# A change to a kernel

A Trainium2 kernel in Tile for eight cores. Each change is traced through the code before it is run; then its result is given, and at the end why.

## The inputs

From the reference program:

~~~python
D_MODEL = 1024
BATCH = 1
SEQ = 256
DEPTH = 2
D_MIX = D_MODEL
LRU_WIDTH = D_MIX // 2
LRU_BLOCKS = 8
LRU_BLOCK_W = LRU_WIDTH // LRU_BLOCKS
LRU_C = 8.0
CONV_WIDTH = 4
CONV_PAD = (CONV_WIDTH // 2, CONV_WIDTH - 1 - CONV_WIDTH // 2)
N_HEADS = 8
N_KV_HEADS = 2
KV_GROUP = N_HEADS // N_KV_HEADS
HEAD_DIM = (D_MIX - LRU_WIDTH) // N_HEADS
ATT_WIDTH = N_HEADS * HEAD_DIM
KV_WIDTH = N_KV_HEADS * HEAD_DIM
WINDOW = 128
BLOCK = 128
N_BUCKETS = 32
MAX_DISTANCE = 128
D_FF = ((8 * D_MODEL // 3 + 255) // 256) * 256
FFN_RES = 0.5
EPS = 1e-6
NEG_INF = -1e30
D_IN = 2 * LRU_WIDTH + ATT_WIDTH + 2 * KV_WIDTH
SPLITS = (LRU_WIDTH, 2 * LRU_WIDTH, 2 * LRU_WIDTH + ATT_WIDTH, 2 * LRU_WIDTH + ATT_WIDTH + KV_WIDTH)
kernel_name = 'hymba_style_rglru_swa_macaron_encoder'
~~~

The reference program's inputs, by name, type and shape, before any split over the cores:

~~~text
x: bfloat16 [1, 256, 1024]
ffn1_norm: bfloat16 [2, 1024]
ffn1_w_gate: bfloat16 [2, 1024, 2816]
ffn1_w_up: bfloat16 [2, 1024, 2816]
ffn1_w_down: bfloat16 [2, 2816, 1024]
mix_norm: bfloat16 [2, 1024]
w_in: bfloat16 [2, 1024, 1792]
conv_w: bfloat16 [2, 4, 512]
conv_b: bfloat16 [2, 512]
lru_w_a: bfloat16 [2, 2, 8, 64, 64]
lru_b_a: bfloat16 [2, 2, 512]
lru_w_x: bfloat16 [2, 2, 8, 64, 64]
lru_b_x: bfloat16 [2, 2, 512]
lru_lambda: bfloat16 [2, 2, 512]
attn_sink: bfloat16 [2, 8]
rel_bias: bfloat16 [32, 8]
lru_out_norm: bfloat16 [2, 512]
attn_out_norm: bfloat16 [2, 512]
w_out: bfloat16 [2, 1024, 1024]
ffn2_norm: bfloat16 [2, 1024]
ffn2_w_gate: bfloat16 [2, 1024, 2816]
ffn2_w_up: bfloat16 [2, 1024, 2816]
ffn2_w_down: bfloat16 [2, 2816, 1024]
final_norm: bfloat16 [1024]
~~~

## The kernel

This version passes the check below.

~~~python
import math
import numpy as np
import ml_dtypes
from concourse import mybir, bass
AF = mybir.ActivationFunctionType
OP = mybir.AluOpType
BF = mybir.dt.bfloat16
F32 = mybir.dt.float32
AXX = mybir.AxisListType.X
ET = mybir.EngineType
CORES = ("core_a", "core_b", "hbm")
EPS = 1e-6
NEG = -1e30
def input_shard_spec():
    last2 = (None, CORES)
    last3 = (None, None, CORES)
    return {
        "ffn1_w_gate": last3, "ffn1_w_up": last3, "ffn1_w_down": last3,
        "ffn2_w_gate": last3, "ffn2_w_up": last3, "ffn2_w_down": last3,
        "w_out": last3,
        "mix_norm": last2, "ffn2_norm": last2, "final_norm": (CORES,),
        "conv_w": last3, "conv_b": last2,
        "lru_w_a": (None, None, CORES, None, None), "lru_w_x": (None, None, CORES, None, None),
        "lru_b_a": last3, "lru_b_x": last3, "lru_lambda": last3,
        "attn_sink": last2, "rel_bias": last2,
    }
def bias_table():
    d = np.arange(512) - 255
    n = np.abs(d)
    nf = np.maximum(n, 1).astype(np.float32)
    large = 8 + (np.log(nf / np.float32(8)) / np.float32(math.log(16)) * np.float32(8)).astype(np.int32)
    large = np.minimum(large, 15)
    bucket = (d > 0).astype(np.int32) * 16 + np.where(n < 8, n, large)
    tab = np.zeros((33, 512), np.float32)
    ok = n <= 128
    tab[bucket[ok], np.arange(512)[ok]] = 1.0
    tab[32, ~ok] = NEG
    return tab.astype(ml_dtypes.bfloat16)
def kernel(tc, ins, outs):
    nc = tc.nc
    out = outs[0]
    GROUPS = [list(range(8))]
    V, S, P, T = nc.vector, nc.scalar, nc.gpsimd, nc.tensor
    tab_dram = nc.inline_tensor(bias_table(), name="bias_tab")
    skew = nc.dram_tensor("skew_scratch", [128, 512], BF)
    pid = nc.sync.partition_id()
    pcol = nc.sync.snap(pid * 64)
    kcol = nc.sync.snap((pid // 4) * 64)
    fcol = nc.sync.snap(pid * 128)
    with tc.sbuf_pool(name="const", bufs=1) as cp, tc.sbuf_pool(name="tmp", bufs=2) as tp, \
            tc.sbuf_pool(name="mix", bufs=1) as mp, \
            tc.psum_pool(name="psg", bufs=4) as pg4, \
            tc.psum_pool(name="psq", bufs=2) as pq2, tc.psum_pool(name="psd", bufs=2) as pd2, \
            tc.manual_schedule(engines={ET.PE, ET.Activation, ET.DVE, ET.Pool, ET.SP}):
        def ps(pool, dt=F32):
            return pool.tile([128, 512] if dt == F32 else [128, 1024], dt, name="ps", tag="ps")
        def ctile(shape, dt, name):
            return cp.tile(shape, dt, name=name)
        xd = {e: [ctile([128, 8, 128], BF, f"xd{e}_{n}") for n in range(2)] for e in (1, 2, 3, 4, 5, 6)}
        sd = {e: [ctile([128, 8, 1], F32, f"sd{e}_{n}") for n in range(2)] for e in (1, 2, 3, 4, 5, 6)}
        hd = {f: [ctile([128 if c < 2 else 96, 8, 128], BF, f"hd{f}_{n}_{c}") for n in range(2) for c in range(3)] for f in range(2)}
        yd = [ctile([128, 8, 256], BF, f"yd{l}") for l in range(2)]
        ysd = [ctile([128, 8, 4], F32, f"ysd{l}") for l in range(2)]
        shared = [t[:] for d in (xd, sd, hd) for v in d.values() for t in v] + [t[:] for t in yd + ysd]
        def dep(a, b):
            tc.add_manual_dep(a.ins, b.ins.name, mybir.DependencyInfo(mybir.DependencyClass.Sync, mybir.DependencyReason.DATA), reason="load window")
        def load(dst, src, after=None, eng=None):
            d = (eng or nc.sync).dma_start(out=dst, in_=src)
            if after is not None:
                dep(d, after)
        xf = ctile([128, 2, 1024], BF, "xf")
        g0row = ctile([8, 128], BF, "g0row")
        lamr = ctile([2, 128], BF, "lamr")
        rows = ctile([15, 128], BF, "rows")
        goro = ctile([16, 128], BF, "goro")
        brow = ctile([1, 2, 128], BF, "brow")
        mg = ctile([65, 2, 2, 5, 128], BF, "mg")
        frow = ctile([1, 128], BF, "frow")
        srow = ctile([1, 2], BF, "srow")
        rb = ctile([33, 1], BF, "rb")
        tab = ctile([33, 512], BF, "tab")
        wab = ctile([64, 2, 2, 128], BF, "wab")
        xo = ctile([128, 2, 128], BF, "xo")
        xin = ins["x"][0].rearrange("(n p) d -> p n d", p=128)
        V.memset(rows[:], 0.0)
        load(xf[:, 0, :], xin[:, 0, :])
        load(xf[:, 1, :], xin[:, 1, :])
        load(g0row[:], ins["ffn1_norm"][0].rearrange("(k p) -> k p", p=128))
        load(lamr[:].rearrange("l (d c) -> l d c", d=2), ins["lru_lambda"][:, :, :])
        small = [(rows[0:2, :], ins["mix_norm"][:, :]), (rows[2:4, :], ins["ffn2_norm"][:, :]),
                 (goro[:, 0:64], ins["attn_out_norm"].rearrange("l (r c) -> (l r) c", c=64)),
                 (goro[:, 64:128], ins["lru_out_norm"].rearrange("l (r c) -> (l r) c", c=64)),
                 (rows[5:6, 0:64], ins["conv_b"][0:1, :]), (rows[10:11, 0:64], ins["conv_b"][1:2, :]),
                 (rows[6:10, 0:64], ins["conv_w"][0]), (rows[11:15, 0:64], ins["conv_w"][1]),
                 (rb[0:32, :], ins["rel_bias"][:, :])]
        small2 = [(brow[:, :, 0:64], ins["conv_b"].rearrange("(o l) c -> o l c", o=1)),
                  (brow[:, :, 64:128], ins["conv_b"].rearrange("(o l) c -> o l c", o=1)),
                  (mg[64:65, :, 0, 0, :].rearrange("o l (d c) -> o l d c", d=2), ins["lru_b_a"].rearrange("(o l) d c -> o l d c", o=1)),
                  (mg[64:65, :, 1, 0, :].rearrange("o l (d c) -> o l d c", d=2), ins["lru_b_x"].rearrange("(o l) d c -> o l d c", o=1)),
                  (frow[:], ins["final_norm"].rearrange("(o f) -> o f", o=1)),
                  (srow[:], ins["attn_sink"].rearrange("l o -> o l"))]
        wgu, wd0, wd1 = {}, {}, {}
        for f in range(4):
            wgu[f] = ctile([128, 8, 2, 352], BF, f"wgu{f}")
            wd0[f] = ctile([128, 8, 256], BF, f"wd0{f}")
            wd1[f] = ctile([96, 8, 128], BF, f"wd1{f}")
        FN = [("ffn1", 0), ("ffn2", 0), ("ffn1", 1), ("ffn2", 1)]
        def load_gu1(f, k0, k1, j, after=None):
            pre, l = FN[f]
            nm = ("_w_gate", "_w_up")[j]
            load(wgu[f][:, k0:k1, j, :], ins[pre + nm][l].rearrange("(k p) f -> p k f", p=128)[:, k0:k1, :], after)
        def load_gu(f, k0, k1, after=None):
            for j in range(2):
                load_gu1(f, k0, k1, j, after)
        def load_d1(f, i, after=None):
            pre, l = FN[f]
            d = ins[pre + "_w_down"][l].rearrange("(r i) f -> r i f", r=8)
            r0 = i % 2 * 4
            if i < 2:
                load(wd0[f][:, r0:r0 + 4], d[r0:r0 + 4, 0:256, :].rearrange("r (p m) f -> p r (m f)", m=2), after)
            else:
                load(wd1[f][:, r0:r0 + 4], d[r0:r0 + 4, 256:352, :].rearrange("r p f -> p r f"), after)
        win = {l: ctile([128, 8, 5, 64], BF, f"win{l}") for l in range(2)}
        wo = {l: ctile([128, 8, 128], BF, f"wo{l}") for l in range(2)}
        def load_win(l, js, after=None):
            w = ins["w_in"][l]
            a = w[:, 0:1536].rearrange("(k p) (j c) -> p k j c", p=128, c=512)
            b = w[:, 1536:1792].rearrange("(k p) (j c) -> p k j c", p=128, c=128)
            for j in js:
                src = a[:, :, j, bass.ds(pcol, 64)] if j < 3 else b[:, :, j - 3, bass.ds(kcol, 64)]
                load(win[l][:, :, j, :], src, after)
        def load_wo(l, after=None):
            o = ins["w_out"][l]
            load(wo[l][64:128], o[0:512, :].rearrange("(r p) f -> p r f", p=64), after)
            load(wo[l][0:64], o[512:1024, :].rearrange("(r p) f -> p r f", p=64), after)
        load_gu(0, 0, 2)
        load_gu(0, 2, 5)
        load_gu(0, 5, 8)
        for i in range(4):
            load_d1(0, i)
        load(tab[:], tab_dram[:, :])
        load(xo[:], xin[:, :, bass.ds(fcol, 128)])
        load(rows[4:5, :], ins["ffn1_norm"][1:2, bass.ds(fcol, 128)])
        load(wab[:, 0].rearrange("c l (d j) -> c l d j", d=2), ins["lru_w_a"].rearrange("l d o c j -> (o c) l d j"))
        load(wab[:, 1].rearrange("c l (d j) -> c l d j", d=2), ins["lru_w_x"].rearrange("l d o c j -> (o c) l d j"))
        load_win(0, range(3))
        wrm = ctile([128, 512], BF, "wrm")
        V.memset(wrm[:], 0.0)
        ident_f = ctile([128, 128], F32, "ident_f")
        P.memset(ident_f[:], 0.0)
        P.affine_select(out=ident_f[:], in_=ident_f[:], compare_op=OP.not_equal, fill=1.0, base=0,
                        pattern=[[-1, 128]], channel_multiplier=1)
        ident = ctile([128, 128], BF, "ident")
        V.tensor_copy(ident[:], ident_f[:])
        ones_b = ctile([65, 256], BF, "ones_b")
        V.memset(ones_b[:], 1.0)
        one_c = ctile([128, 1], BF, "one_c")
        V.memset(one_c[:], 1.0)
        nhalf = ctile([128, 2], F32, "nhalf")
        V.memset(nhalf[:], -0.5)
        selF = ctile([128, 128], BF, "selF")
        selR = ctile([128, 128], BF, "selR")
        P.memset(selF[:], 0.0)
        P.memset(selR[:], 0.0)
        P.tensor_scalar(out=selF[0:64, 64:128], in0=ident[0:64, 0:64], scalar1=0.5, scalar2=1.0, op0=OP.mult, op1=OP.mult)
        P.tensor_scalar(out=selR[64:128, 64:128], in0=ident[64:128, 64:128], scalar1=0.5, scalar2=1.0, op0=OP.mult, op1=OP.mult)
        P.memset(rb[32:33, :], 1.0)
        xp = ctile([64, 259], BF, "xp")
        P.memset(xp[:], 0.0)
        for a in small + small2[:4]:
            load(*a, eng=nc.gpsimd)
        dact = ctile([1, 2], F32, "dact")
        V.memset(dact[:], 0.5)
        def preload(func):
            S.activation(out=dact[:, 1:2], in_=dact[:, 0:1], func=func)
        preload(AF.Exp)
        def warm(k, pool=None):
            pw = ps(pool or pq2)
            for i in range(k):
                T.matmul(pw[:], lhsT=wrm[:, 0:128], rhs=wrm[:], start=True, stop=True)
        warm(7)
        s_half = ctile([128, 2], F32, "s_half")
        s_neg = ctile([128, 2], F32, "s_neg")
        pgt = ps(pd2, BF)
        T.transpose(pgt[:, 8:10], lamr[:], ident[0:2, 0:2])
        T.transpose(pgt[:, 0:8], g0row[:], ident[0:8, 0:8])
        gl0 = ctile([128, 10], F32, "gl0")
        V.tensor_copy(gl0[:], pgt[:, 0:10])
        lam = gl0[:, 8:10]
        al = ctile([128, 2], F32, "al")
        ml = ctile([128, 2], F32, "ml")
        V.tensor_scalar(out=ml[:], in0=lam, scalar1=-1.0, scalar2=0.0, op0=OP.mult, op1=OP.max)
        V.scalar_tensor_tensor(out=al[:], in0=ml[:], scalar=2.0, in1=lam, op0=OP.mult, op1=OP.add)
        el = ctile([128, 2], F32, "el")
        S.activation(out=el[:], in_=al[:], func=AF.Exp, scale=-1.0)
        xT0 = ctile([128, 8, 2, 128], BF, "xT0")
        def xt0(k):
            px = ps(pd2 if k % 2 else pq2, BF)
            for n in range(2):
                T.transpose(px[:, n * 128:(n + 1) * 128], xf[:, n, k * 128:(k + 1) * 128], ident[:])
            src = px[:, 0:256].rearrange("p (n t) -> p n t", n=2)
            if k in (5, 7):
                S.activation(out=xT0[:, k], in_=src, func=AF.Copy, scale=gl0[:, k:k + 1])
            else:
                V.tensor_scalar(out=xT0[:, k], in0=src, scalar1=gl0[:, k:k + 1], scalar2=None, op0=OP.mult)
        rstd = {}
        def make_rstd(e, n, v):
            r = ctile([128, 1], F32, f"rstd{e}_{n}")
            P.tensor_tensor(out=r[:], in0=v[:], in1=nhalf[:, 0:1], op=OP.pow)
            rstd[e, n] = r
        junk, junk2 = (ctile([128, 1024], BF, f"junk{i}") for i in range(2))
        ss0 = [ctile([128, 1], F32, f"ss0{n}") for n in range(2)]
        def first_rstd():
            V.scalar_tensor_tensor(out=junk2[:], in0=xf[:, 1, :], scalar=1.0, in1=xf[:, 1, :], op0=OP.mult, op1=OP.mult, accum_out=ss0[1][:])
            for n in range(2):
                v = tp.tile([128, 1], F32, name="v")
                V.tensor_scalar(out=v[:], in0=ss0[n][:], scalar1=1.0 / 1024, scalar2=EPS, op0=OP.mult, op1=OP.add)
                make_rstd(0, n, v)
        col = ctile([128, 15], F32, "col")
        hg = ctile([128, 5], F32, "hg")
        gco = ctile([128, 16], BF, "gco")
        epsc = ctile([128, 1], F32, "epsc")
        V.memset(epsc[:], EPS)
        cdiag = ctile([64, 2, 4, 64], BF, "cdiag")
        gfin = ctile([128, 128], F32, "gfin")
        bias = ctile([128, 2, 258], BF, "bias")
        sinkc = ctile([128, 2], F32, "sinkc")
        GI = {1: 0, 2: 2, 3: 4, 4: 1, 5: 3}
        xres, xg = [None, None], [None, None]
        pcs = []
        def cols_mm():
            pc = ps(pd2, BF)
            pcs.append(pc)
            T.transpose(pc[:, 0:15], rows[:], ident[0:15, 0:15])
            T.transpose(pc[:, 272:288], goro[:], ident[0:16, 0:16])
            for n in range(2):
                T.transpose(pc[:, 16 + n * 128:144 + n * 128], xo[:, n, :], ident[:])
        def setup_cols():
            pc = pcs[0]
            V.tensor_copy(col[:], pc[:, 0:15])
            V.tensor_scalar(out=hg[:], in0=col[:, 0:5], scalar1=0.5, scalar2=None, op0=OP.mult)
            V.tensor_copy(gco[:], pc[:, 272:288])
            px = pc[:, 16:272]
            for n in range(2):
                xres[n] = tp.tile([128, 128], F32, name=f"xr{n}")
                V.tensor_copy(xres[n][:], px[:, n * 128:(n + 1) * 128])
        def taps(out, mat, c, n, eng):
            w = out.shape[-1]
            eng.tensor_tensor(out=out, in0=mat.unsqueeze(1).to_broadcast([64, n, w]), in1=col[0:64, c:c + n].unsqueeze(2).to_broadcast([64, n, w]), op=OP.mult)
        def setup_conv(l):
            taps(cdiag[:, l], ident[0:64, 0:64], 6 + 5 * l, 4, P)
            taps(mg[0:64, l, 0], wab[:, 0, l, :], 5 + 5 * l, 5, P)
        def setup_conv2(l, eng):
            taps(mg[0:64, l, 1], wab[:, 1, l, :], 5 + 5 * l, 5, eng)
        rbb = ctile([33, 128], BF, "rbb")
        bv = ctile([128, 512], BF, "bv")
        pbs = []
        def bias_row():
            V.tensor_copy(rbb[:], rb[:, 0:1].to_broadcast([33, 128]))
        def bias_mm():
            pb = ps(pd2)
            pbs.append(pb)
            T.matmul(pb[:], lhsT=rbb[:], rhs=tab[:], start=True, stop=True)
        def bias_out():
            S.activation(out=bv[:], in_=pbs[0][:], func=AF.Copy)
        def bias_skew(after):
            load(skew[:, :], bv[:], after)
            load(bias[:, :, 0:256], bass.AP(skew[:, :].tensor, 255, [[511, 128], [-128, 2], [1, 256]]))
        def set_sink(l):
            V.tensor_copy(bias[:, :, 256:257], sinkc[:, l:l + 1].to_broadcast([128, 2]).unsqueeze(2))
        def setup_rows():
            pb = ps(pq2)
            T.matmul(pb[:, 0:128], lhsT=ones_b[0:1, 0:128], rhs=frow[:], start=True, stop=True)
            T.matmul(pb[:, 128:130], lhsT=ones_b[0:1, 0:128], rhs=srow[:], start=True, stop=True)
            V.tensor_copy(gfin[:], pb[:, 0:128])
            V.tensor_copy(sinkc[:], pb[:, 128:130])
            set_sink(0)
        with tc.collective(replica_groups=GROUPS, shared_outs=shared, sems=64) as cc:
            used = [0]
            pend, late = [], []
            def flush():
                while pend:
                    pend.pop(0)()
            def bcast(dst, src, pat):
                i = used[0]
                used[0] += 1
                cc.remote_dma_broadcast_einops(dst, src, remote_sem=cc.sems[i], repeat=pat)
                cc.wait_inc(cc.sems[i], 16, acquire=[dst])
            def rr(e, n):
                if e == 0:
                    return
                v = tp.tile([128, 1], F32, name="v")
                jk = tp.tile([128, 8], F32, name="jk")
                V.tensor_scalar(out=jk[:], in0=sd[e][n][:, :, 0], scalar1=1.0 / 1024, scalar2=EPS,
                                op0=OP.mult, op1=OP.add, accum_out=v[:])
                make_rstd(e, n, v)
            pub, hooks = {}, {}
            def set_xg(e, n):
                if e in GI:
                    xg[n] = tp.tile([128, 128], F32, name=f"xg{n}")
                    P.tensor_scalar(out=xg[n][:], in0=xres[n][:], scalar1=col[:, GI[e]:GI[e] + 1], scalar2=1.0, op0=OP.mult, op1=OP.mult)
            def publish(e, n, p, half):
                xs = tp.tile([128, 128], BF, name="xs")
                g = (hg if half else col)[:, GI[e]:GI[e] + 1]
                xn = tp.tile([128, 128], F32, name=f"xr{n}")
                def total():
                    V.scalar_tensor_tensor(out=xn[:], in0=p, scalar=0.5 if half else 1.0, in1=xres[n][:], op0=OP.mult, op1=OP.add)
                    xres[n] = xn
                first = False
                if first:
                    total()
                pub[e, n] = V.scalar_tensor_tensor(out=xs[:], in0=p, scalar=g, in1=xg[n][:], op0=OP.mult, op1=OP.add)
                bcast(xd[e][n][:], xs[:], "R p t -> S p R t")
                if not first:
                    total()
                sq = tp.tile([128, 128], BF, name="sqx")
                S.activation(out=sq[:], in_=xn[:], func=AF.Square)
                def rest():
                    pss = ps(pq2)
                    T.matmul(pss[:, 0:1], lhsT=sq[:], rhs=one_c[:], start=True, stop=True)
                    ssc = tp.tile([128, 1], F32, name="ssc")
                    c = V.tensor_copy(ssc[:], pss[:, 0:1])
                    if (e, n) in hooks:
                        hooks[e, n](c)
                    bcast(sd[e][n][:], ssc[:].rearrange("p (o f) -> p o f", o=1)[:, 0, :], "R p f -> S p R f")
                    set_xg(e + 1, n)
                return rest
            def publish_final(n, p):
                xn = tp.tile([128, 128], F32, name=f"xr{n}")
                V.scalar_tensor_tensor(out=xn[:], in0=p, scalar=0.5, in1=xtok[n][:], op0=OP.mult, op1=OP.add)
                ssc = tp.tile([128, 1], F32, name="ssc")
                jq = tp.tile([128, 128], BF, name="jq")
                S.activation(out=jq[:], in_=xn[:], func=AF.Square, accum_out=ssc[:])
                xs = tp.tile([128, 128], BF, name="xs")
                V.tensor_tensor(out=xs[:], in0=xn[:], in1=gfin[:], op=OP.mult)
                bcast(sd[6][n][:], ssc[:].rearrange("p (o f) -> p o f", o=1)[:, 0, :], "R p f -> S p R f")
                bcast(xd[6][n][:], xs[:], "R p t -> S p R t")
            xtok = {}
            def make_xtok():
                for n in range(2):
                    pt = ps(pq2)
                    T.transpose(pt[:, 0:128], xres[n][:], ident_f[:])
                    xtok[n] = ctile([128, 128], F32, f"xtok{n}")
                    S.activation(out=xtok[n][:], in_=pt[:, 0:128], func=AF.Copy)
            def xT(e, n, k):
                return xT0[:, k, n, :] if e == 0 else xd[e][n][:, k, :]
            def ffn(f, e, early=None, last=None, gap=None):
                w = wgu[f]
                tokmaj = f == 3
                pm, hh = {}, {}
                WD = (128, 128, 96)
                def reg(n, c):
                    if e > 0:
                        return pm[n, c][:, 0:2 * WD[c]]
                    p = pm[n, c % 2]
                    return p[:, 0:256] if c < 2 else p[:, 256:448]
                def mm(n, c, k):
                    rhs = w[:, k, :, 256:352] if c == 2 else w[:, k, :, c:256:2]
                    T.matmul(reg(n, c), lhsT=xT(e, n, k), rhs=rhs, start=(k == 0 and e > 0), stop=(k == 7), skip_group_check=(e == 0))
                def ev(n, c):
                    r = rstd[e, n][:]
                    W = WD[c]
                    s = tp.tile([128, W], BF, name=f"s{c}")
                    hh[n, c] = tp.tile([128, W], BF, name=f"h{c}")
                    p = reg(n, c)
                    S.activation(out=s[:], in_=p[:, 0:W], func=AF.Silu, scale=r)
                    V.scalar_tensor_tensor(out=hh[n, c][:], in0=p[:, W:2 * W], scalar=r, in1=s[:], op0=OP.mult, op1=OP.mult)
                def tr(n, c):
                    W = 128 if c < 2 else 96
                    q = ps(pq2, BF)
                    T.transpose(q[0:W, 0:128], hh[n, c][:], ident[:])
                    hs = tp.tile([W, 128], BF, name=f"hs{c}")
                    i = V.tensor_copy(hs[:], q[0:W, 0:128])
                    bcast(hd[f % 2][n * 3 + c][:], hs[:], "R p t -> S p R t")
                    return i
                pdn = {}
                def dn(n, c, r0=0, r1=8):
                    for R in range(r0, r1):
                        a, b = hd[f % 2][n * 3 + c][:, R, :], wd1[f][:, R, :] if c == 2 else wd0[f][:, R, c * 128:(c + 1) * 128]
                        if not tokmaj:
                            a, b = b, a
                        T.matmul(pdn[n][:, 0:128], lhsT=a, rhs=b, start=(c == 0 and R == 0), stop=(c == 2 and R == 7))
                def fin(n):
                    if tokmaj:
                        publish_final(n, pdn[n][:, 0:128])
                        return None
                    return publish(e + 1, n, pdn[n][:, 0:128], True)
                rr(e, 0)
                for n in range(2):
                    for b in range(3 if e > 0 else 2):
                        pm[n, b] = ps(pd2 if b == 2 else pg4)
                if e == 0:
                    for b in pm.values():
                        T.matmul(b[:], lhsT=wrm[:, 0:128], rhs=wrm[:], start=True, stop=False, skip_group_check=True)
                    S.activation(out=junk[:], in_=xf[:, 0, :], func=AF.Square, accum_out=ss0[0][:])
                    preload(AF.Silu)
                    def mmk(n, k):
                        for c in range(3):
                            mm(n, c, k)
                    xt0(0)
                    xt0(1)
                    xt0(2)
                    for n, k, x in ((0, 0, 3), (0, 1, 4), (1, 0, 5), (1, 1, 6), (0, 2, 7)):
                        mmk(n, k)
                        xt0(x)
                    first_rstd()
                    bias_row()
                    for n, k in ((0, 3), (0, 4), (1, 2), (1, 3), (0, 5), (0, 6), (0, 7)):
                        mmk(n, k)
                    for a in small2[4:]:
                        load(*a, eng=nc.gpsimd)
                    for c in range(3):
                        ev(0, c)
                    for k in (4, 5, 6, 7):
                        for c in range(3):
                            mm(1, c, k)
                        if k > 4:
                            tr(0, k - 5)
                    ev(1, 0)
                    warm(2)
                    ev(1, 1)
                    tr(1, 0)
                    ev(1, 2)
                    bias_mm()
                    load_win(0, (3,), tr(1, 1))
                    bias_out()
                    cols_mm()
                    tr(1, 2)
                    setup_cols()
                    pdn[0], pdn[1] = ps(pd2), ps(pg4)
                    dn(0, 0)
                    setup_rows()
                    for n in range(2):
                        set_xg(1, n)
                    setup_conv(0)
                    dn(0, 1)
                    dn(0, 2)
                else:
                    for c in range(3):
                        for k in range(8):
                            mm(0, c, k)
                            if k == 7 and c == 0:
                                flush()
                            if k == 4 and c == 2:
                                tr(0, 0)
                        ev(0, c)
                        if c == 1:
                            rr(e, 1)
                            if f == 1:
                                while late:
                                    late.pop()()
                    for c in range(3):
                        for k in range(8):
                            mm(1, c, k)
                            if c == 0 and k in (1, 5):
                                i = tr(0, 1 + k // 5)
                                if gap and k == 5:
                                    gap(i)
                            if c == 2 and k == 1:
                                tr(1, 0)
                        ev(1, c)
                    pdn[0], pdn[1] = ps(pg4), ps(pg4)
                    dn(0, 0, 0, 3)
                    tr(1, 1)
                    dn(0, 0, 3, 8)
                    dn(0, 1, 0, 5)
                    tr(1, 2)
                    dn(0, 1, 5, 8)
                    dn(0, 2)
                if tokmaj:
                    make_xtok()
                if f == 0:
                    S.activation(out=el[:], in_=el[:], func=AF.Ln, bias=1.0)
                    V.scalar_tensor_tensor(out=s_half[:], in0=ml[:], scalar=1.0, in1=el[:], op0=OP.mult, op1=OP.add)
                    V.tensor_scalar(out=s_neg[:], in0=s_half[:], scalar1=4.0, scalar2=None, op0=OP.mult)
                    V.tensor_scalar(out=s_half[:], in0=s_half[:], scalar1=-4.0, scalar2=None, op0=OP.mult)
                if f in (0, 2):
                    preload(AF.Exp)
                r = fin(0)
                if early:
                    early()
                dn(1, 0)
                dn(1, 1)
                if r:
                    r()
                dn(1, 2)
                if tokmaj:
                    rr(6, 0)
                r = fin(1)
                if last:
                    last()
                if r:
                    pend.append(r)
                if e == 0:
                    pend.append(lambda: setup_conv2(0, V))
                    late.append(lambda: (setup_conv(1), setup_conv2(1, P)))
            def mixer(l, e, after_y):
                w = win[l]
                gs = slice(64, 128)
                t12, prt, t3 = [ps(pg4), ps(pg4)], ps(pg4), ps(pg4)
                pr = prt[:, 0:256]
                pcv, pax, pxx = ps(pd2), ps(pd2), t3
                G = mp.tile([128, 128], F32, name="G")
                g2 = mp.tile([128, 128], F32, name="g2")
                gt = mp.tile([128, 128], F32, name="gt")
                gp = (gs, slice(0, 64))
                GC = math.sqrt(2.0 / math.pi)
                qs = mp.tile([64, 256], BF, name="qs")
                ks = mp.tile([64, 256], BF, name="ks")
                vs = mp.tile([128, 2, 64], BF, name="vs")
                pl = []
                def conv(n, p=None, j=None):
                    p = pcv if p is None else p
                    lo, hi = ((0, 126), (126, 256))[n]
                    for i in range(4):
                        mv = xp[:, lo + i:hi + i]
                        f, r = (cdiag[:, l, i, :], cdiag[:, l, i, :]) if j is None else (mg[0:64, l, j, i + 1, 0:64], mg[0:64, l, j, i + 1, 64:128])
                        T.matmul(p[0:64, lo:hi], lhsT=f, rhs=mv, start=False, stop=(i == 3), skip_group_check=True)
                        T.matmul(p[64:128, 256 - hi:256 - lo], lhsT=r, rhs=mv[:, ::-1], start=False, stop=(i == 3), skip_group_check=True)
                def gate_bias(j):
                    p = (pax, pxx)[j]
                    T.matmul(p[:, 0:256], lhsT=mg[:, l, j, 0, :], rhs=ones_b[:], start=True, stop=False, skip_group_check=True)
                T.matmul(pcv[:, 0:256], lhsT=brow[:, l, :], rhs=ones_b[0:1, :], start=True, stop=False, skip_group_check=True)
                rr(e, 0)
                for n in range(2):
                    h = slice(n * 128, (n + 1) * 128)
                    for k in range(8):
                        T.matmul(t12[n][:, 0:128], lhsT=w[:, k, 0:2, :], rhs=xT(e, n, k), start=(k == 0), stop=(k == 7))
                    for k in range(8):
                        if n == 0 and k == 5:
                            flush()
                        T.matmul(t12[n][:, 128:256], lhsT=w[:, k, 2:4, :], rhs=xT(e, n, k), start=(k == 0), stop=(k == 7))
                    if n == 0:
                        gate_bias(0)
                    else:
                        cs = mp.tile([128, 256], F32, name="cs")
                        S.activation(out=cs[:], in_=t12[1][:, 0:256], func=AF.Copy)
                        conv(0, pax, 0)
                    T.matmul(pr[:, h], lhsT=rstd[e, n][:, 0:1].to_broadcast([128, 128]), rhs=ident_f[:], start=True, stop=True)
                    if n:
                        R, cc_ = pr[:, h], cs
                        gate_bias(1)
                        conv(0, pxx, 1)
                    else:
                        cc_ = t12[n]
                        R = mp.tile([128, 128], F32, name="prs")
                        S.activation(out=R[:], in_=pr[:, h], func=AF.Copy)
                        rr(e, 1)
                    q = cc_[:, 128:256]
                    V.tensor_tensor(out=xp[:, 2 + n * 128:130 + n * 128], in0=cc_[0:64, 0:128], in1=R[0:64], op=OP.mult)
                    V.scalar_tensor_tensor(out=qs[:, h], in0=q[0:64], scalar=0.125, in1=R[0:64], op0=OP.mult, op1=OP.mult)
                    V.tensor_tensor(out=ks[:, h], in0=q[64:128], in1=R[64:128], op=OP.mult)
                    V.tensor_tensor(out=G[gp[n]], in0=cc_[gs, 0:128], in1=R[gs], op=OP.mult)
                P.tensor_tensor(out=g2[:], in0=G[:], in1=G[:], op=OP.mult)
                P.tensor_scalar(out=g2[:], in0=g2[:], scalar1=0.044715, scalar2=1.0, op0=OP.mult, op1=OP.add)
                P.tensor_tensor(out=g2[:], in0=g2[:], in1=G[:], op=OP.mult)
                conv(1, pax, 0)
                conv(1, pxx, 1)
                for m in range(2):
                    p = ps(pq2)
                    T.matmul(p[:, 0:257], lhsT=ident[:], rhs=bias[:, m, 0:257], start=True, stop=False, skip_group_check=True)
                    T.matmul(p[:, 0:256], lhsT=qs[:, m * 128:(m + 1) * 128], rhs=ks[:], start=False, stop=True, skip_group_check=True)
                    pl.append(p)
                warm(2, pg4)
                conv(0)
                conv(1)
                t3 = ps(pg4)
                for n in range(2):
                    for k in range(8):
                        T.matmul(t3[:, n * 64:(n + 1) * 64], lhsT=xT(e, n, k), rhs=w[:, k, 4, :], start=(k == 0), stop=(k == 7))
                warm(2, pg4)
                ng, pe, rs = {}, {}, {}
                def neg(n):
                    ng[n] = mp.tile([128, 1], F32, name=f"ng{n}")
                    V.tensor_reduce(out=ng[n][:], in_=pl[n][:, 0:257], axis=AXX, op=OP.max, negate=True)
                for n in range(2):
                    pe[n] = mp.tile([128, 258], BF, name=f"pe{n}")
                    rs[n] = mp.tile([128, 1], F32, name=f"rs{n}")
                def softexp(n):
                    S.activation(out=pe[n][:, 0:257], in_=pl[n][:, 0:257], func=AF.Exp, bias=ng[n][:], accum_out=rs[n][:])
                Tr = mp.tile([128, 256], F32, name="Tr")
                S.activation(out=Tr[:], in_=pax[:, 0:256], func=AF.Tanh, scale=0.5)
                L = mp.tile([128, 256], F32, name="L")
                V.tensor_scalar(out=L[:], in0=Tr[:], scalar1=1.0, scalar2=s_half[:, l:l + 1], op0=OP.add, op1=OP.mult)
                Ti = mp.tile([128, 256], F32, name="Ti")
                S.activation(out=Ti[:], in_=pxx[:, 0:256], func=AF.Tanh, scale=0.5)
                neg(0)
                neg(1)
                th = mp.tile([128, 256], F32, name="th")
                S.activation(out=th[:], in_=Tr[:], func=AF.Tanh, scale=s_neg[:, l:l + 1], bias=s_neg[:, l:l + 1])
                av = mp.tile([128, 256], F32, name="av")
                S.activation(out=av[:], in_=L[:], func=AF.Exp)
                softexp(0)
                S.activation(out=gt[:], in_=g2[:], func=AF.Tanh, scale=GC)
                softexp(1)
                a2 = mp.tile([128, 256], F32, name="a2")
                V.tensor_tensor(out=a2[:], in0=av[:], in1=av[:], op=OP.mult)
                m = mp.tile([128, 256], F32, name="m")
                V.scalar_tensor_tensor(out=m[:], in0=a2[:], scalar=1.0, in1=th[:], op0=OP.add, op1=OP.mult)
                P.tensor_tensor(out=wo[l][:], in0=wo[l][:], in1=gco[:, l * 8:l * 8 + 8].unsqueeze(2).to_broadcast([128, 8, 128]), op=OP.mult)
                sq = mp.tile([128, 256], BF, name="sq")
                S.activation(out=sq[:], in_=m[:], func=AF.Sqrt, scale=0.25)
                ptp = [ps(pg4, BF) for _ in range(2)]
                for n in range(2):
                    V.reciprocal(rs[n][:], rs[n][:])
                    pn = mp.tile([128, 256], BF, name=f"pn{n}")
                    V.tensor_scalar(out=pn[:], in0=pe[n][:, 0:256], scalar1=rs[n][:], scalar2=None, op0=OP.mult)
                    for kt in range(2):
                        T.transpose(ptp[kt][:, n * 128:n * 128 + 128], pn[:, kt * 128:(kt + 1) * 128], ident[:])
                wv = mp.tile([128, 256], BF, name="wv")
                V.scalar_tensor_tensor(out=wv[:], in0=Ti[:], scalar=1.0, in1=pcv[:, 0:256], op0=OP.add, op1=OP.mult)
                warm(1)
                V.tensor_copy(vs[:].rearrange("p n c -> p (n c)"), t3[:, 0:128])
                pT = [mp.tile([128, 256], BF, name=f"pT{kt}") for kt in range(2)]
                V.tensor_scalar(out=pT[0][:], in0=ptp[0][:, 0:256], scalar1=rstd[e, 0][:], scalar2=None, op0=OP.mult)
                S.activation(out=pT[1][:], in_=ptp[1][:, 0:256], func=AF.Copy, scale=rstd[e, 1][:])
                pat = ps(pg4)
                for kt in range(2):
                    T.matmul(pat[0:64, 0:256], lhsT=vs[:, kt, :], rhs=pT[kt][:], start=(kt == 0), stop=(kt == 1))
                uv = mp.tile([128, 256], BF, name="uv")
                V.tensor_tensor(out=uv[:], in0=wv[:], in1=sq[:], op=OP.mult)
                hsc = mp.tile([128, 256], BF, name="hsc")
                V.tensor_tensor_scan(hsc[:], av[:], uv[:], 0.0, OP.mult, OP.add)
                gl = mp.tile([128, 256], F32, name="gl")
                for n in range(2):
                    V.scalar_tensor_tensor(out=gl[gs, n * 128:(n + 1) * 128], in0=gt[gp[n]], scalar=1.0, in1=G[gp[n]], op0=OP.add, op1=OP.mult)
                yb = mp.tile([128, 256], BF, name="yb")
                sqy = mp.tile([128, 256], BF, name="sqy")
                yss = mp.tile([128, 4], F32, name="yss")
                def ysum(j):
                    hp = slice(j * 64, j * 64 + 64)
                    pys = ps(pq2)
                    for n in range(2):
                        T.matmul(pys[:, n:n + 1], lhsT=sqy[hp, n * 128:(n + 1) * 128], rhs=one_c[hp, :], start=True, stop=True)
                    return V.tensor_copy(yss[:, 2 * j:2 * j + 2], pys[:, 0:2])
                S.activation(out=yb[0:64], in_=pat[0:64, 0:256], func=AF.Copy)
                bcast(yd[l][0:64], yb[0:64], "R p t -> S p R t")
                S.activation(out=sqy[0:64], in_=pat[0:64, 0:256], func=AF.Square)
                ph = ps(pd2)
                T.matmul(ph[:, 0:256], lhsT=selF[:], rhs=hsc[:], start=True, stop=False)
                T.matmul(ph[:, 0:256], lhsT=selR[:], rhs=hsc[:][:, ::-1], start=False, stop=True)
                warm(1)
                V.tensor_tensor(out=yb[gs], in0=ph[gs, 0:256], in1=gl[gs], op=OP.mult)
                bcast(yd[l][64:128], yb[gs], "R p t -> S p R t")
                V.tensor_tensor(out=sqy[gs], in0=yb[gs], in1=yb[gs], op=OP.mult)
                ysum(0)
                warm(1)
                c = ysum(1)
                bcast(ysd[l][:], yss[:], "R p f -> S p R f")
                after_y(c)
                yv = mp.tile([128, 4], F32, name="yv")
                V.tensor_reduce(out=yv[:], in_=ysd[l][:].rearrange("p r f -> p f r"), axis=AXX, op=OP.add)
                yq = mp.tile([128, 4], F32, name="yq")
                pa, pb = [ps(pg4), ps(pg4)], [ps(pg4), ps(pg4)]
                def om(p, n, j):
                    hp = slice(j * 64, j * 64 + 64)
                    for R in range(8):
                        T.matmul(p[n][:, 0:128], lhsT=yd[l][hp, R, n * 128:(n + 1) * 128], rhs=wo[l][hp, R, :], start=(R == 0), stop=(R == 7))
                om(pa, 0, 0)
                om(pa, 1, 0)
                om(pb, 0, 1)
                om(pb, 1, 1)
                sb = {}
                def out_copy(j, n):
                    sb[j, n] = mp.tile([128, 128], BF, name=f"sb{j}{n}")
                    S.activation(out=sb[j, n][:], in_=(pa, pb)[j][n][:, 0:128], func=AF.Copy)
                out_copy(0, 0)
                S.activation(out=yq[:], in_=yv[:], func=AF.Sqrt, scale=1.0 / 512, bias=epsc[:])
                out_copy(0, 1)
                out_copy(1, 0)
                out_copy(1, 1)
                yrs = mp.tile([128, 4], F32, name="yrs")
                V.reciprocal(yrs[:], yq[:])
                rest, pts = [], []
                for n in range(2):
                    dg = mp.tile([128, 2, 128], BF, name=f"dg{n}")
                    for j in range(2):
                        V.tensor_scalar(out=dg[:, j, :], in0=ident[:], scalar1=yrs[:, 2 * j + n:2 * j + n + 1], scalar2=None, op0=OP.mult)
                    pts.append(ps(pd2))
                    for j in range(2):
                        T.matmul(pts[n][:, 0:128], lhsT=sb[j, n][:], rhs=dg[:, j, :], start=(j == 0), stop=(j == 1))
                for n in range(2):
                    rest.append(publish(e + 1, n, pts[n][:, 0:128], False))
                preload(AF.Silu)
                warm(4)
                for r in rest:
                    r()
            def w_m0(c):
                load_wo(0, c)
                load_gu(1, 0, 4, c)
                load_gu(1, 4, 8, c)
                for i in range(2):
                    load_d1(1, i, c)
            def w_m1(c):
                load_win(1, (4,), c)
                load_wo(1, c)
                load_gu(3, 0, 4, c)
                load_gu(3, 4, 8, c)
                for i in range(2):
                    load_d1(3, i, c)
            hooks[1, 1] = w_m0
            hooks[2, 1] = lambda c: [load_gu1(2, *a, c) for a in ((0, 4, 1), (4, 8, 0), (4, 8, 1))]
            hooks[3, 0] = lambda c: load_win(1, (1,), c)
            hooks[3, 1] = lambda c: (load_d1(2, 2, c), load_win(1, (0,), c))
            hooks[4, 1] = w_m1
            ffn(0, 0, early=lambda: bias_skew(pub[1, 0]), last=lambda: load_win(0, (4,), pub[1, 1]))
            mixer(0, 1, lambda c: (load_d1(1, 2, c), load_d1(1, 3, c), load_gu1(2, 0, 4, 0, c)))
            set_sink(1)
            ffn(1, 2, early=lambda: load_win(1, (3,), pub[3, 0]), last=lambda: load_d1(2, 1, pub[3, 1]), gap=lambda c: load_d1(2, 0, c))
            ffn(2, 3, gap=lambda c: (load_d1(2, 3, c), load_win(1, (2,), c)))
            mixer(1, 4, lambda c: [load_d1(3, i, c) for i in (2, 3)])
            ffn(3, 5)
            rr(6, 1)
            for n in range(2):
                for j in range(2):
                    o = (junk, junk2)[n][:, j * 512:(j + 1) * 512]
                    i = xd[6][n][:, 4 * j:4 * j + 4].rearrange("p r f -> p (r f)")
                    V.tensor_scalar(out=o, in0=i, scalar1=rstd[6, n][:], scalar2=None, op0=OP.mult)
                    (nc.scalar if n and j else nc.sync).dma_start(out=out[0, n * 128:(n + 1) * 128, j * 512:(j + 1) * 512], in_=o)
~~~

## The check

Each version is built for the chip and then run in the instruction-level simulator with its race detector on. The run must end, and the outputs must be finite and agree with the reference within bounds. A version can fail by a data race, a semaphore race, a deadlock, NaN or inf, wrong values, a read of memory that it has not written, or a refusal by the build. The simulator fills memory that was never written with NaN and refuses most reads of bytes that still belong to an earlier tile. Tile gives a tile its slot at its first write; tiles of one tag take their slots in the order in which the code first writes them, while other ready work may be reordered; a deadlock over slots is found when the kernel is built.

## Change 1, to the kernel above

~~~diff
--- before.py
+++ after.py
@@ -56,7 +56,7 @@
             return pool.tile([128, 512] if dt == F32 else [128, 1024], dt, name="ps", tag="ps")
         def ctile(shape, dt, name):
             return cp.tile(shape, dt, name=name)
-        xd = {e: [ctile([128, 8, 128], BF, f"xd{e}_{n}") for n in range(2)] for e in (1, 2, 3, 4, 5, 6)}
+        xd = {e: [ctile([128, 8, 130 if e == 6 and n == 0 else 128], BF, f"xd{e}_{n}") for n in range(2)] for e in (1, 2, 3, 4, 5, 6)}
         sd = {e: [ctile([128, 8, 1], F32, f"sd{e}_{n}") for n in range(2)] for e in (1, 2, 3, 4, 5, 6)}
         hd = {f: [ctile([128 if c < 2 else 96, 8, 128], BF, f"hd{f}_{n}_{c}") for n in range(2) for c in range(3)] for f in range(2)}
         yd = [ctile([128, 8, 256], BF, f"yd{l}") for l in range(2)]
@@ -290,8 +290,9 @@
                 if e == 0:
                     return
                 v = tp.tile([128, 1], F32, name="v")
-                jk = tp.tile([128, 8], F32, name="jk")
-                V.tensor_scalar(out=jk[:], in0=sd[e][n][:, :, 0], scalar1=1.0 / 1024, scalar2=EPS,
+                parts = xd[6][0][:, :, 128:130] if (e, n) == (6, 0) else sd[e][n][:]
+                jk = tp.tile([128, 8, 2], F32, name="jk")
+                V.tensor_scalar(out=jk[:, :, 0:parts.shape[-1]], in0=parts, scalar1=1.0 / 1024, scalar2=EPS,
                                 op0=OP.mult, op1=OP.add, accum_out=v[:])
                 make_rstd(e, n, v)
             pub, hooks = {}, {}
@@ -331,10 +332,14 @@
                 ssc = tp.tile([128, 1], F32, name="ssc")
                 jq = tp.tile([128, 128], BF, name="jq")
                 S.activation(out=jq[:], in_=xn[:], func=AF.Square, accum_out=ssc[:])
-                xs = tp.tile([128, 128], BF, name="xs")
-                V.tensor_tensor(out=xs[:], in0=xn[:], in1=gfin[:], op=OP.mult)
-                bcast(sd[6][n][:], ssc[:].rearrange("p (o f) -> p o f", o=1)[:, 0, :], "R p f -> S p R f")
-                bcast(xd[6][n][:], xs[:], "R p t -> S p R t")
+                xs = tp.tile([128, 130], BF, name="xs6")[:, 0:128 if n else 130]
+                V.tensor_tensor(out=xs[:, 0:128], in0=xn[:], in1=gfin[:], op=OP.mult)
+                if n:
+                    bcast(sd[6][n][:], ssc[:].rearrange("p (o f) -> p o f", o=1)[:, 0, :], "R p f -> S p R f")
+                else:
+                    V.tensor_copy(xs[:, 128:129], ssc[:])
+                    V.tensor_tensor(out=xs[:, 129:130], in0=ssc[:], in1=xs[:, 128:129], op=OP.subtract)
+                bcast(xd[6][n][:], xs, "R p t -> S p R t")
             xtok = {}
             def make_xtok():
                 for n in range(2):
@@ -484,8 +489,6 @@
                 if r:
                     r()
                 dn(1, 2)
-                if tokmaj:
-                    rr(6, 0)
                 r = fin(1)
                 if last:
                     last()
@@ -535,12 +538,10 @@
                     else:
                         cs = mp.tile([128, 256], F32, name="cs")
                         S.activation(out=cs[:], in_=t12[1][:, 0:256], func=AF.Copy)
-                        conv(0, pax, 0)
                     T.matmul(pr[:, h], lhsT=rstd[e, n][:, 0:1].to_broadcast([128, 128]), rhs=ident_f[:], start=True, stop=True)
                     if n:
                         R, cc_ = pr[:, h], cs
-                        gate_bias(1)
-                        conv(0, pxx, 1)
+                        conv(0, pax, 0)
                     else:
                         cc_ = t12[n]
                         R = mp.tile([128, 128], F32, name="prs")
@@ -554,13 +555,17 @@
                 P.tensor_tensor(out=g2[:], in0=G[:], in1=G[:], op=OP.mult)
                 P.tensor_scalar(out=g2[:], in0=g2[:], scalar1=0.044715, scalar2=1.0, op0=OP.mult, op1=OP.add)
                 P.tensor_tensor(out=g2[:], in0=g2[:], in1=G[:], op=OP.mult)
-                conv(1, pax, 0)
-                conv(1, pxx, 1)
-                for m in range(2):
+                def logits(m):
                     p = ps(pq2)
                     T.matmul(p[:, 0:257], lhsT=ident[:], rhs=bias[:, m, 0:257], start=True, stop=False, skip_group_check=True)
                     T.matmul(p[:, 0:256], lhsT=qs[:, m * 128:(m + 1) * 128], rhs=ks[:], start=False, stop=True, skip_group_check=True)
                     pl.append(p)
+                gate_bias(1)
+                conv(1, pax, 0)
+                conv(0, pxx, 1)
+                logits(0)
+                conv(1, pxx, 1)
+                logits(1)
                 warm(2, pg4)
                 conv(0)
                 conv(1)
@@ -582,14 +587,14 @@
                 S.activation(out=Tr[:], in_=pax[:, 0:256], func=AF.Tanh, scale=0.5)
                 L = mp.tile([128, 256], F32, name="L")
                 V.tensor_scalar(out=L[:], in0=Tr[:], scalar1=1.0, scalar2=s_half[:, l:l + 1], op0=OP.add, op1=OP.mult)
-                Ti = mp.tile([128, 256], F32, name="Ti")
-                S.activation(out=Ti[:], in_=pxx[:, 0:256], func=AF.Tanh, scale=0.5)
                 neg(0)
                 neg(1)
                 th = mp.tile([128, 256], F32, name="th")
                 S.activation(out=th[:], in_=Tr[:], func=AF.Tanh, scale=s_neg[:, l:l + 1], bias=s_neg[:, l:l + 1])
                 av = mp.tile([128, 256], F32, name="av")
                 S.activation(out=av[:], in_=L[:], func=AF.Exp)
+                Ti = mp.tile([128, 256], F32, name="Ti")
+                S.activation(out=Ti[:], in_=pxx[:, 0:256], func=AF.Tanh, scale=0.5)
                 softexp(0)
                 S.activation(out=gt[:], in_=g2[:], func=AF.Tanh, scale=GC)
                 softexp(1)
@@ -710,10 +715,12 @@
             ffn(2, 3, gap=lambda c: (load_d1(2, 3, c), load_win(1, (2,), c)))
             mixer(1, 4, lambda c: [load_d1(3, i, c) for i in (2, 3)])
             ffn(3, 5)
+            rr(6, 0)
             rr(6, 1)
             for n in range(2):
                 for j in range(2):
                     o = (junk, junk2)[n][:, j * 512:(j + 1) * 512]
-                    i = xd[6][n][:, 4 * j:4 * j + 4].rearrange("p r f -> p (r f)")
-                    V.tensor_scalar(out=o, in0=i, scalar1=rstd[6, n][:], scalar2=None, op0=OP.mult)
+                    o3 = o.rearrange("p (r f) -> p r f", f=128)
+                    i = xd[6][n][:, 4 * j:4 * j + 4, 0:128]
+                    V.tensor_scalar(out=o3, in0=i, scalar1=rstd[6, n][:], scalar2=None, op0=OP.mult)
                     (nc.scalar if n and j else nc.sync).dma_start(out=out[0, n * 128:(n + 1) * 128, j * 512:(j + 1) * 512], in_=o)
~~~

### Trace

1. The hunks in order.
 - `xd[6][0]` widens from [128,8,128] to [128,8,130] BF.
 - `rr` takes `parts` (either `xd[6][0][:, :, 128:130]` or `sd[e][n][:]`), and `jk` becomes [128,8,2] F32.
 - `publish_final` gets tag `xs6`. For n=0 it packs the sum of squares into columns 128 and 129 and drops the `sd[6][0]` broadcast.
 - `ffn` loses `rr(6, 0)` in the token-major path.
 - In the mixer's n=1 pass, `conv(0, pax, 0)` moves behind the `pr` matmul, while `gate_bias(1)` and `conv(0, pxx, 1)` leave the loop.
 - `logits(m)` replaces the loop over m and is interleaved with the convolutions.
 - The `Ti` activation moves behind `av`.
 - At the end `rr(6, 0)` is added, and the output stage reads a 3-D slice of `xd[6]` into `o3`.

2. Shapes of the packed broadcast. For n=0, `xs` is [128,130], the destination is [128,8,130] and the pattern is `R p t -> S p R t`, so t is 130 on both sides. For n=1, `xs` is columns 0:128 of a 130-wide tile and the destination stays 128 wide. Columns 128:130 of that second tile are never written and never read. `xs` is already a slice, so passing `xs` instead of `xs[:]` gives the same kind of operand. One run is 260 bytes; the row starts are multiples of 260, hence of 2, which suits bf16.

3. Who writes columns 128 and 129 before they are sent? `V.tensor_copy(xs[:, 128:129], ssc[:])` writes bf16(ssc), and the subtraction writes bf16(ssc − hi) to 129. `ssc` comes from `accum_out` of the Square on ScalarE. The subtraction reads a column that VectorE has just written. The Trainium skill warns that such a same-engine read-after-write needs a semaphore, even with the DRAIN. These are tile accesses, so Tile records the dependency and emits that wait. The broadcast reads all 130 columns after three tracked writes. All operands are in SBUF and begin at partition 0.

4. Does hi plus lo lose the statistic? Two bf16 pieces carry about 16 significant bits, so the relative error is around 1e-5. `rr` now scales 16 values instead of 8. If EPS is added per element, the total goes from 8e-6 to 16e-6; if op1 only folds, it changes less. Against a mean square of the residual stream, neither shows in a bf16 output.

5. `rr` for the other exchanges: `parts` is [128,8,1] and the output `jk[:, :, 0:1]` is [128,8,1], so the shapes agree. For (6,0) both are [128,8,2]. `accum_out` is [128,1] F32 and must gather every free element. The engine streams a partition's whole pattern through one accumulator, so an extra free dimension changes only the addressing. The printed lines do not show how the builder checks this shape; this remains a small uncertainty. Both inputs are one SBUF tensor with immediate scalars.

6. Waits that go with the removed broadcast. Each `bcast` takes its own semaphore from `used[0]`, so the count falls by one and stays within its former use of the 64. The wait for `xd[6][0]` carries `acquire=[dst]`, which covers columns 128:130 as well as the data. `rr(6, 0)` now follows `fin(1)`, so both remote writes are posted before either statistic is read, and no core waits before sending. `xd[6][0]` is written once, so no later remote write meets a reader.

7. `sd[6][0]` stays in `shared` but nothing writes or reads it now. Does that fail? No printed line reads it. How the collective treats an unused shared tile is not shown, and no verdict can rest on that.

8. Output stage. `o` is [128,512]; rearranged with f=128 it is [128,4,128], and `i` is [128,4,128] with row step 130 for n=0 and 128 for n=1. For j=0 rows 0..3 are read, for j=1 rows 4..7. `junk` and `junk2` are completely overwritten before each DMA. Statistic columns are excluded by `0:128`.

9. Mixer, first convolution. `conv(0, pax, 0)` has lo=0, hi=126, i up to 3, so it reads `xp` columns 0..128. n=0 wrote columns 2..129 and column 1 and below were zeroed, so data is present. The n=1 write covers 130..257 and comes after. `gate_bias(0)`, with `start=True` over columns 0:256 on 128 partitions, precedes it in the n=0 pass.

10. `pxx`. The new order is `gate_bias(1)`, `conv(1, pax, 0)`, `conv(0, pxx, 1)`, `logits(0)`, `conv(1, pxx, 1)`, `logits(1)`. Could a start flag destroy a partial sum? The Trainium skill says `first_mm` clears bits for one bank only. `gate_bias(1)` is the first matmul in the `pxx` bank; the logits start their own `pq2` banks, and `pax` is another bank. Columns 0:126 and 126:256 (and their mirror) are each added onto the bias. `mg[0:64, l, 1]` for l=0 is written by the pending `setup_conv2(0, V)`, run by `flush()` at n=0, k=5; for l=1 it is written in `late`, during ffn 1.

11. Slots of `pg4`, in first-write order: `t12[0]`, `prt`, `t12[1]`, `pxx`, unchanged. The next `warm(2, pg4)` needs a bank whose readers are the n=0 VectorE lines; the new `t3` and the second warm need `t12[1]` (read by `cs`) and `prt` (read by the n=1 VectorE lines). None of those readers needs later PE work. `ptp` may need the `pxx` bank, released by `Ti`. ScalarE runs `Tr`, `th`, `av`, `Ti`, `softexp(0)`; the transposes into `ptp` need `pn`, hence `softexp`, which is already behind `Ti`. No cycle forms.

12. Cross-engine order around `Ti`: `av` needs `L`, which needs only `Tr`; `softexp` needs `neg`, fed by logits issued before `warm`. `qs` and `ks` are finished before `logits(0)`. `wv`, the only reader of `Ti`, is much later. In `pq2`, the two logits tiles keep both banks until the exponentials, and the next `warm(1)` in that pool comes after `wv` in the code; `softexp` does not depend on it.

13. Weighing. No fault was followed to a failure. The riskiest access is `xd[6][0][:, :, 128:130]`, closed by the three writes to `xs` and the single broadcast acquiring the whole tile. The remaining doubt is builder treatment of the 3-D accumulate and of the idle `sd[6][0]`. The forecast is that the version passes.

Verdict before the run: it passes the check (chance of passing: 80 in 100).

### Result

The version passed the check.

## Why change 1 passed

A near version produced NaN or inf:

~~~text
concourse.bass_interp.WorkerFailure: Worker process crashed during simulation: 3 (exit code 1)
Worker 3 raised bass_rust.NonfiniteError: xs6_1857 has 1 nan elements, 0.006009615384615385%
~~~

From that version to this one:

~~~diff
--- before.py
+++ after.py
@@ -291,6 +291,7 @@
                     return
                 v = tp.tile([128, 1], F32, name="v")
-                jk = tp.tile([128, 8], F32, name="jk")
-                V.tensor_scalar(out=jk[:], in0=(xd[6][0][:, :, 128:130].bitcast(F32) if (e, n) == (6, 0) else sd[e][n][:])[:, :, 0], scalar1=1.0 / 1024, scalar2=EPS,
+                parts = xd[6][0][:, :, 128:130] if (e, n) == (6, 0) else sd[e][n][:]
+                jk = tp.tile([128, 8, 2], F32, name="jk")
+                V.tensor_scalar(out=jk[:, :, 0:parts.shape[-1]], in0=parts, scalar1=1.0 / 1024, scalar2=EPS,
                                 op0=OP.mult, op1=OP.add, accum_out=v[:])
                 make_rstd(e, n, v)
@@ -337,5 +338,6 @@
                     bcast(sd[6][n][:], ssc[:].rearrange("p (o f) -> p o f", o=1)[:, 0, :], "R p f -> S p R f")
                 else:
-                    S.activation(out=xs[:, 128:130].bitcast(F32), in_=ssc[:], func=AF.Copy)
+                    V.tensor_copy(xs[:, 128:129], ssc[:])
+                    V.tensor_tensor(out=xs[:, 129:130], in0=ssc[:], in1=xs[:, 128:129], op=OP.subtract)
                 bcast(xd[6][n][:], xs, "R p t -> S p R t")
             xtok = {}
~~~

The easiest place to break is the sum of squares that now rides in columns 128 and 129 of `xd[6][0]`. The passing lines write two ordinary bf16 numbers: `V.tensor_copy(xs[:, 128:129], ssc[:])` stores the rounded value and the `OP.subtract` stores the remainder. `ssc` is a finite sum of squares, so both pieces are finite. Every later reader takes them as bf16, and `rr` adds both while scaling.

The near version instead wrote `xs[:, 128:130].bitcast(F32)`. That put raw fp32 bits into a bf16 tile: one half-word is the fp32's upper half, and the other is low mantissa bits with no meaning as bf16. When those low bits happen to have an all-ones exponent field and a nonzero fraction, they read as NaN.

The message fits: `xs6_1857` has 1 NaN, 0.006009615 percent, and 1/(128 × 130) is that figure. So the 130-column tile of n=0 was tested as bf16. The broadcast `bcast(xd[6][n][:], xs, ...)` is likely the access that tested it, since the message names only the tile.

The rule, that an operand read which is tested for finiteness is tested in the dtype of the view through which it is read, is settled from the simulator's source; the broadcast reads `xs` without a bitcast, so as bf16. That raw bits would survive a byte-for-byte move on a chip is not run.

The trace in hindsight. Steps 3 and 4 decided it: both columns are written before sending, and the hi/lo pair keeps the value. They did not ask whether each half is finite as bf16, which is what the near version failed on.

False words:
- Step 6, "both remote writes": three broadcasts are made, `xd[6][0]`, `sd[6][1]` and `xd[6][1]`. Its "no core waits before sending" is also false: `dn(1, ...)` reads acquired `hd` before `fin(1)`.
- Step 8, "completely overwritten before each DMA": each `tensor_scalar` writes 512 of 1024 columns, the half that its DMA sends.
- Step 12, "`L`, which needs only `Tr`": it also reads `s_half[:, l:l + 1]`.

The pass settles, for the simulator, the 3-D accumulate of step 5 and the idle `sd[6][0]` of step 7.

To carry over. When an fp32 statistic is packed into a bf16 tile in this kernel, check that each half-word is a finite bf16 value in its own right, because where the simulator tests a read it does so in the dtype of its view, and the broadcast reads the tile as bf16; a hi/lo pair is, a bitcast may not be.
